# A change to a kernel

A Trainium2 kernel in raw Bass. Each change is traced through the code before it is run; then its result is given, and at the end why.

## The inputs

From the reference program:

~~~python
D_MODEL = 1024
BATCH = 1
SEQ = 256
DEPTH = 2
DEC_BATCH = 1
DEC_SEQ = 256
PAST_LEN = 128
RG_WIDTH = D_MODEL // 2
RG_BLOCKS = 8
RG_BLOCK_DIM = RG_WIDTH // RG_BLOCKS
CONV_WIDTH = 4
RG_C = 8.0
RW_HEADS = 8
RW_HEAD_DIM = (D_MODEL // 2) // RW_HEADS
RW_WIDTH = RW_HEADS * RW_HEAD_DIM
DECAY_LORA = 32
ICL_LORA = 32
GATE_LORA = 64
RW_IN = 3 * RW_WIDTH + DECAY_LORA + ICL_LORA + GATE_LORA
REC_IN = 2 * RG_WIDTH + RW_IN
RW_GN_EPS = 64e-5
ATT_HEADS = 16
ATT_KV_HEADS = 4
ATT_GROUP = ATT_HEADS // ATT_KV_HEADS
ATT_HEAD_DIM = D_MODEL // ATT_HEADS
WINDOW = 128
ATT_BLOCK = 128
KEY_SPAN = ATT_BLOCK + 2 * WINDOW
ATT_IN = (ATT_HEADS + 2 * ATT_KV_HEADS) * ATT_HEAD_DIM
N_GROUPS = 4
EXPERTS_PER_GROUP = 8
N_EXPERTS = N_GROUPS * EXPERTS_PER_GROUP
TOP_K = 2
EXPERT_FF = 512
MOE_BLOCK = 128
RMS_EPS = 1e-6
NEG_INF = -1e30
N_REC = (DEPTH + 1) // 2
N_ATT = DEPTH // 2
kernel_name = "hybrid_bidir_rglru_rwkv7_swa_hmoe"
~~~

The reference program's inputs, by name, type and shape:

~~~text
x_prompt: float32 [1, 256, 1024]
x_sample: float32 [1, 256, 1024]
norm_mix: float32 [2, 1024]
norm_ffn: float32 [2, 1024]
rec_w_in: float32 [1, 1024, 2688]
rg_conv_w: float32 [1, 4, 512]
rg_conv_b: float32 [1, 512]
rg_wa: float32 [1, 2, 8, 64, 64]
rg_ba: float32 [1, 2, 512]
rg_wx: float32 [1, 2, 8, 64, 64]
rg_bx: float32 [1, 2, 512]
rg_lambda: float32 [1, 2, 512]
rw_mu_l: float32 [1, 1664]
rw_mu_r: float32 [1, 1664]
rw_w0: float32 [1, 2, 512]
rw_w_up: float32 [1, 2, 32, 512]
rw_a0: float32 [1, 2, 512]
rw_a_up: float32 [1, 2, 32, 512]
rw_g_up: float32 [1, 64, 512]
rw_k_k: float32 [1, 512]
rw_k_a: float32 [1, 512]
rw_r_k: float32 [1, 8, 64]
rw_ln_w: float32 [1, 512]
rw_ln_b: float32 [1, 512]
rec_w_out: float32 [1, 1024, 1024]
att_w_in: float32 [1, 1024, 1536]
att_q_norm: float32 [1, 64]
att_k_norm: float32 [1, 64]
att_sink: float32 [1, 16]
att_w_out: float32 [1, 1024, 1024]
moe_wg1: float32 [2, 1024, 4]
moe_bg1: float32 [2, 4]
moe_wg2: float32 [2, 4, 1024, 8]
moe_bg2: float32 [2, 4, 8]
moe_w_gate: float32 [2, 32, 1024, 512]
moe_w_up: float32 [2, 32, 1024, 512]
moe_w_down: float32 [2, 32, 512, 1024]
~~~

## The kernel

This version passes the check below. Parts that the changes do not touch are left out, as marked.

~~~python
from contextlib import ExitStack
import numpy as np
import concourse.bass as bass
from concourse import mybir
F32 = mybir.dt.float32
U32 = mybir.dt.uint32
ALU = mybir.AluOpType
ACT = mybir.ActivationFunctionType
AX = mybir.AxisListType
P = 128
D = 1024
KC = D // P
SEQ = 256
NSEQ = 2
T = SEQ * NSEQ
TT = T // P
RG = 512
FT = RG // P
CONV = 4
HD = 64
REC_IN = 2688
NF = REC_IN // P
RW_EPS = 64e-5
RMS_EPS = 1e-6
DECAY = float(np.exp(-0.5))
# ... lines 26 to 28 left out
EXPERTS = 32
GROUPS = 4
EPG = 8
FF = 512
CAP = 64
OVER = 2 * T // CAP
SLOTS = 6
NEG = -1e30
V_MIX, V_FFN, V_CW, V_CB, V_BA, V_BX, V_LAM, V_W0, V_A0, V_KK, V_KA, V_RK, V_LNW, V_LNB, V_END = (
    0, 16, 32, 48, 52, 60, 68, 76, 84, 92, 96, 100, 104, 108, 112)
B_MUL, B_MUR, B_QK, B_END = 0, 13, 26, 28
def trunk(nc, a, y_prompt, y_sample):
    ctx = ExitStack()
    with ctx:
# ... lines 43 to 46 left out
        ring = sb("ring", [P, SLOTS, 4096])
        X = sb("X", [P, TT, D])
        hT = sb("hT", [P, KC, T])
# ... lines 50 to 53 left out
        blk = sb("blk", [P, P])
        chunkmask = sb("chunkmask", [P, 2, 4, P])
        lvlmask = sb("lvlmask", [P, 2, LEVELS, P])
        VA = sb("VA", [P, V_END])
# ... lines 58 to 64 left out
        bank = [ctx.enter_context(nc.psum_tensor(f"bank{i}", [P, 512], F32)) for i in range(8)]
        def carve(base, at, shape):
            n = int(np.prod(shape))
            v = base[:, at:at + n]
            if len(shape) == 2:
                v = v.rearrange("p (a b) -> p a b", a=shape[0])
            if len(shape) == 3:
                v = v.rearrange("p (a b c) -> p a b c", a=shape[0], b=shape[1])
            if len(shape) == 4:
                v = v.rearrange("p (a b c d) -> p a b c d", a=shape[0], b=shape[1], c=shape[2])
            return v, at + n
        AR = arena[:, :]
        at = 0
        pad, at = carve(AR, at, [2, NSEQ, SEQ + 3])
        rT, at = carve(AR, at, [FT, T])
        kT, at = carve(AR, at, [FT, T])
        vT, at = carve(AR, at, [FT, T])
        wag, at = carve(AR, at, [T])
        WA, at = carve(AR, at, [8, P])
        WX, at = carve(AR, at, [8, P])
        LUP, at = carve(AR, at, [2, RG])
        assert at <= 10764
        vrows = vT[:, 0, 0:2 * P].rearrange("p (a b) -> p a b", a=2)
        vcur = pad.rearrange("p a b c -> p (a b c)")[:, 0:T]
        yback, _ = carve(pad.rearrange("p a b c -> p (a b c)"), T, [2, 256])
# ... lines 90 to 96 left out
        rgg = mixT[:, 0:FT, :]
        xc = mixT[:, FT:, :]
        yT = mixT[:, FT:, :]
        RT = ring[:, 2:6, :].rearrange("p a b -> p (a b)")
# ... lines 101 to 122 stand in the diff
            if len(v.shape) > 1:
                v = v.rearrange(f"{' '.join(names)} -> ({' '.join(names)})")
            return v.rearrange("(n p) -> n p", p=P)
        x_loaded, vec_loaded, brow_loaded, rgw_loaded, rgw_zero, router_loaded = (
            sem(n) for n in ("x_loaded", "vec_loaded", "brow_loaded", "rgw_loaded", "rgw_zero", "router_loaded"))
        slot_loaded = [sem(f"slot{i}_loaded") for i in range(SLOTS)]
        consts_ready, vrows_turned, v_ready, pad_zero = (
            sem(n) for n in ("consts_ready", "vrows_turned", "v_ready", "pad_zero"))
# ... lines 131 to 133 left out
        gemm_done, gemm_out, pad_free, mixed_in, wag_act = (
            sem(n) for n in ("gemm_done", "gemm_out", "pad_free", "mixed_in", "wag_act"))
        sg_free, sp_ready, lam_ready = sem("sg_free"), sem("sp_ready"), sem("lam_ready")
        rg_exp, rg_q, rg_sqrt, gelu_in, gelu_tanh, gelu_ready, rg_done = (
            sem(n) for n in ("rg_exp", "rg_q", "rg_sqrt", "gelu_in", "gelu_tanh", "gelu_ready", "rg_done"))
        kk_raw, kk_sq, kk_ready = sem("kk_raw"), sem("kk_sq"), sem("kk_ready")
# ... lines 140 to 150 left out
        slot = [ring[:, s, :] for s in range(SLOTS)]
        def first_chunks(t, d):
            return [2 * b + (1 if d else 0) for b in range(NSEQ)]
        def y_chunks(ft, cs):
            return yT[:, bass.ds(ft, 1), :].rearrange("p a b -> p (a b)").rearrange(
                "p (b c t) -> p b c t", b=NSEQ, c=2)[:, :, cs, :]
        XU = [0, 8, 16, 24]
        NORM_COL = [V_MIX, V_FFN, V_MIX + KC, V_FFN + KC]
        def act_norm(act, j):
# ... lines 160 to 163 left out
            for t in range(TT):
                ins = nc.scalar.activation(xn[:, t, :], X[:, t, :], ACT.Square, accum_out=ssq[:, t:t + 1])
            ins.then_inc(ssq_ready, 1)
            act.wait_ge(ssq_ready, j + 1)
            nc.scalar.activation(rstd[:, :], ssq[:, :], ACT.Sqrt, scale=1.0 / D, bias=eps_rms).then_inc(rms_ready, 1)
        def dve_norm(dve, step, j):
            dve.wait_ge(rms_ready, j + 1)
            step(nc.vector.reciprocal(rstd[:, :], rstd[:, :]))
# ... lines 172 to 182 left out
        def act_hT(act, j):
            for c in range(KC):
                act.wait_ge(hT_raw, KC * j + c + 1)
                nc.scalar.activation(hT[:, c, :], bank[c % 2][:, :], ACT.Copy,
                                     scale=VA[:, NORM_COL[j] + c:NORM_COL[j] + c + 1]).then_inc(hT_ready, 1)
        eps_rms = small[:, 60:61]
        eps_gn = small[:, 61:62]
        c0 = small[:, 0:13]
        sp8 = small[:, 13:21]
        nsp8 = small[:, 21:29]
# ... lines 193 to 202 stand in the diff
        onehot, at = carve(AR, at, [2, TT, CAP])
        xg, at = carve(AR, at, [2, KC, CAP])
        hT2, at = carve(AR, at, [2, FF // P, CAP])
        sg, at = carve(AR, at, [2, FF])
        hb, at = carve(AR, at, [2, FF])
        ob, at = carve(AR, at, [2, 512])
        rows, at = carve(AR, at, [4, D])
        lg, at = carve(AR, at, [TT, 36])
        goh, at = carve(AR, at, [TT, GROUPS])
        gex, at = carve(AR, at, [TT, GROUPS])
        fine, at = carve(AR, at, [TT, GROUPS, EPG])
        fsel, at = carve(AR, at, [TT, EPG])
        eoh, at = carve(AR, at, [2, TT, EPG])
        E12, at = carve(AR, at, [2, TT, EXPERTS])
        Eany, at = carve(AR, at, [TT, EXPERTS])
        rank, at = carve(AR, at, [TT, EXPERTS])
        key, at = carve(AR, at, [EXPERTS + 2, TT])
        mg, at = carve(AR, at, [8, TT])
        dest_f, at = carve(AR, at, [2, TT])
        wtok, at = carve(AR, at, [2, TT])
        wall, at = carve(AR, at, [EXPERTS, TT])
        extra, at = carve(AR, at, [EXPERTS])
        before, at = carve(AR, at, [EXPERTS])
        over_e, at = carve(AR, at, [OVER])
        over_at, at = carve(AR, at, [OVER])
        over_tmp = rows[:, 1, 0:OVER * EXPERTS].rearrange("p (k e) -> p k e", k=OVER)
        assert at <= 10764, at
# ... lines 230 to 232 left out
        iota64 = sb("iota64", [P, CAP])
# ... lines 234 to 236 left out
        expert_rows = [nc.dram_tensor(f"expert_rows{l}", (EXPERTS * CAP, D), F32).ap() for l in range(2)]
        iota_ready, bb_raw, tables_ready = sem("iota_ready"), sem("bb_raw"), sem("tables_ready")
        lg_done, g_shift, g_exp, f_shift, f_exp, choice_ready, rank_done, route_ready = (
            sem(n) for n in ("lg_done", "g_shift", "g_exp", "f_shift", "f_exp", "choice_ready", "rank_done", "route_ready"))
        moe = [dict((n, sem(n)) for n in (
            "onehot_ready", "xg_raw", "xg_ready", "gu_done", "sg_ready", "hb_ready", "h_turned", "hT_out", "down_done",
# ... lines 243 to 245 left out
        over = [dict((n, sem(f"over_{n}{l}")) for n in (
            "loaded0", "loaded1", "loaded2", "onehot", "xg_raw", "xg", "gu", "sg", "hb", "turned", "hT", "down", "ob",
# ... lines 248 to 251 left out
        def ge(eng, s, v):
            if not (isinstance(v, int) and v <= 0):
# ... lines 254 to 258 left out
        def sp_moe(sp, l):
            m = moe[l]
            def pair(i):
                for par in range(2):
                    e = 2 * i + par
                    for k, name in enumerate(("moe_w_gate", "moe_w_up", "moe_w_down")):
                        s = (N0[l] + 3 * par + k) % SLOTS
                        if isinstance(i, int):
# ... lines 267 to 270 left out
                        src = a[name][l, bass.ds(e, 1)].rearrange("a (c p) f -> p (a c) f", p=P)
# ... lines 272 to 275 left out
        def act_moe(act, l):
# ... lines 277 to 281 left out
            def pair(i):
                for par in range(2):
                    e = 2 * i + par
                    act.wait_ge(m["gu_done"], EXPERTS * l + e + 1)
                    nc.scalar.activation(sg[0:CAP, par, :], bank[par][0:CAP, :], ACT.Silu).then_inc(m["sg_ready"], 1)
# ... lines 287 to 293 left out
                    for h in range(2):
                        act.dma_start(expert_rows[l][bass.ds(e * CAP, CAP), h * 512:(h + 1) * 512],
                                      ob[h * CAP:(h + 1) * CAP, par, :]).then_inc(ob_stored[par], 16)
            pairs(act, pair)
            act_over(act, l)
        def dve_first(step, out, x, m, n):
            step(nc.vector.tensor_reduce(m, x, AX.X, ALU.max))
            step(nc.vector.tensor_tensor(out, x, m.unsqueeze(2).to_broadcast([P, TT, n]), ALU.is_equal))
            step(nc.vector.tensor_tensor(out, out, tie[:, 0:n].unsqueeze(1).to_broadcast([P, TT, n]), ALU.mult))
            step(nc.vector.tensor_reduce(mg[:, 7, :], out, AX.X, ALU.max))
            step(nc.vector.tensor_tensor(out, out, mg[:, 7, :].unsqueeze(2).to_broadcast([P, TT, n]), ALU.is_equal))
        def dve_moe(dve, step, l):
# ... lines 306 to 309 left out
            step(nc.vector.tensor_tensor(lg, bank[2][:, 0:144].rearrange("p (t e) -> p t e", t=TT),
                                         bb[:, b:b + 36].unsqueeze(1).to_broadcast([P, TT, 36]), ALU.add))
            dve_first(step, goh, lg[:, :, 0:GROUPS], mg[:, 0, :], GROUPS)
            nc.vector.tensor_tensor(gex, lg[:, :, 0:GROUPS], mg[:, 0, :].unsqueeze(2).to_broadcast([P, TT, GROUPS]),
                                    ALU.subtract).then_inc(g_shift, 1)
            step(nc.vector.tensor_tensor(fine, lg[:, :, GROUPS:].rearrange("p t (g e) -> p t g e", g=GROUPS),
                                         goh.unsqueeze(3).to_broadcast([P, TT, GROUPS, EPG]), ALU.mult))
            step(nc.vector.tensor_reduce(fsel, fine.rearrange("p t g e -> p t e g"), AX.X, ALU.add))
# ... lines 318 to 321 left out
            for k in range(2):
                step(nc.vector.tensor_tensor(E12[:, k, :, :].rearrange("p t (g e) -> p t g e", g=GROUPS),
                                             goh.unsqueeze(3).to_broadcast([P, TT, GROUPS, EPG]),
                                             eoh[:, k, :, :].unsqueeze(2).to_broadcast([P, TT, GROUPS, EPG]), ALU.mult))
            nc.vector.tensor_tensor(Eany, E12[:, 0, :, :], E12[:, 1, :, :], ALU.add).then_inc(choice_ready, 1)
            dve.wait_ge(g_exp, l + 1)
            step(nc.vector.tensor_reduce(mg[:, 4, :], gex, AX.X, ALU.add))
            step(nc.vector.reciprocal(mg[:, 4, :], mg[:, 4, :]))
            dve.wait_ge(f_exp, l + 1)
            step(nc.vector.tensor_scalar(mg[:, 5, :], mg[:, 3, :], 1.0, None, ALU.add))
# ... lines 332 to 351 stand in the diff
            step(nc.vector.tensor_reduce(over_e, over_tmp, AX.X, ALU.add))
            step(nc.vector.tensor_tensor(over_tmp, over_tmp, extra.unsqueeze(1).to_broadcast([P, OVER, EXPERTS]), ALU.mult))
            step(nc.vector.tensor_reduce(over_at, over_tmp, AX.X, ALU.add))
            step(nc.vector.tensor_tensor(over_at, iota64[:, 0:OVER], over_at, ALU.subtract))
            step(nc.vector.tensor_scalar(over_at, over_at, 1.0, float(CAP), ALU.add, ALU.mult))
            step(nc.vector.tensor_scalar(over_e, over_e, float(EXPERTS - 1), None, ALU.min))
            step(nc.vector.tensor_copy(over_i[:, 0:OVER], over_e))
            step(nc.vector.tensor_copy(over_i[:, OVER:OVER + 1], before[:, EXPERTS - 1:EXPERTS]))
            for k in range(2):
                step(nc.vector.scalar_tensor_tensor(for_key, rank, float(CAP), E12[:, k, :, :], ALU.is_lt, ALU.mult))
                step(nc.vector.tensor_reduce(mg[:, 6, :], for_key, AX.X, ALU.add))
                step(nc.vector.tensor_tensor(wtok[:, k, :], wtok[:, k, :], mg[:, 6, :], ALU.mult))
            step(nc.vector.tensor_scalar(rank, rank, float(CAP - 1), None, ALU.min))
            for k in range(2):
                step(nc.vector.tensor_tensor(for_key, rank, ebase[:, :].unsqueeze(1).to_broadcast([P, TT, EXPERTS]), ALU.add))
                step(nc.vector.tensor_tensor(for_key, for_key, E12[:, k, :, :], ALU.mult))
# ... lines 368 to 385 stand in the diff
                    dve.wait_ge(m["sg_ready"], EXPERTS * l + e + 1)
                    nc.vector.tensor_tensor(hb[0:CAP, par, :], sg[0:CAP, par, :], bank[par][CAP:2 * CAP, :],
                                            ALU.mult).then_inc(m["hb_ready"], 1)
                    build(e + 2, par)
                    gathered(e + 1, 1 - par)
            pairs(dve, pair)
            dve_over(dve, l, gcol)
# ... lines 393 to 399 left out
        def pool_moe(pool, l):
            pool.wait_ge(route_ready, l + 1)
# ... lines 402 to 404 left out
            for k in range(2):
                for t in range(TT):
# ... lines 407 to 409 left out
                    nc.gpsimd.indirect_dma_start(rows[:, i % 4, :], None, expert_rows[l][:, :],
                                                 bass.IndirectOffsetOnAxis(ap=dest[:, i:i + 1], axis=0)
                                                 ).then_inc(rows_loaded[i % 4], 16)
        def pe_moe(pe, l):
# ... lines 414 to 424 left out
            for t in range(TT):
                o = bank[3][:, t * EXPERTS:(t + 1) * EXPERTS]
                mm = nc.tensor.matmul(o, chunkmask[:, 0, 0, :], Eany[:, t, :], start=True, stop=(t == 0))
                for b in range(t):
                    mm = nc.tensor.matmul(o, ones[:, :], Eany[:, b, :], start=False, stop=(b == t - 1))
            for t in range(TT):
                mm = nc.tensor.matmul(bank[3][:, TT * EXPERTS:(TT + 1) * EXPERTS], ones[:, :], Eany[:, t, :],
                                      start=(t == 0), stop=(t == TT - 1))
            mm.then_inc(rank_done, 1)
            def gather(e, par):
                pe.wait_ge(m["onehot_ready"], (EXPERTS + 2) * l + e + 1)
                for c in range(KC):
                    for t in range(TT):
# ... lines 438 to 444 stand in the diff
                    e = 2 * i + par
                    n0 = N0[l] + 3 * par
                    W = [slot[(n0 + k) % SLOTS] for k in range(3)]
                    loaded = lambda k: pe.wait_ge(slot_loaded[(n0 + k) % SLOTS], 16 * ((n0 + k) // SLOTS + 1) + 16 * i)
                    pe.wait_ge(m["xg_ready"], (EXPERTS + 1) * l + e + 1)
                    loaded(0)
                    loaded(1)
                    for c in range(KC):
                        for k in range(2):
                            mm = nc.tensor.matmul(bank[par][k * CAP:(k + 1) * CAP, :], xg[:, par, c, :],
# ... lines 455 to 458 left out
                    for f in range(4):
                        mm = nc.tensor.matmul(bank[4 + par][:, f * CAP:(f + 1) * CAP], hb[0:CAP, par, f * P:(f + 1) * P],
                                              ident[0:CAP, 0:CAP], start=True, stop=True)
# ... lines 462 to 465 left out
                    for f in range(4):
                        for h in range(2):
                            mm = nc.tensor.matmul(bank[6 + par][h * CAP:(h + 1) * CAP, :], hT2[:, par, f, :],
# ... lines 469 to 473 left out
        def further(eng, l, body):
            eng.wait_ge(route_ready, l + 1)
# ... lines 476 to 479 left out
        def sp_over(sp, l):
            o = over[l]
            sp.wait_ge(moe[l]["down_done"], EXPERTS * (l + 1))
            def block_(k):
                e = sp.value_load(over_i[0:1, bass.ds(k, 1)], min_val=0, max_val=EXPERTS - 1)
                for j, name in enumerate(("moe_w_gate", "moe_w_up", "moe_w_down")):
                    src = a[name][l, bass.ds(e, 1)].rearrange("a (c p) f -> p (a c) f", p=P)
# ... lines 487 to 492 left out
        over_oT = rows[0:CAP, 0, 0:TT * P]
        def act_over(act, l):
            o = over[l]
            def block_(k):
                act.wait_ge(o["gu"], k + 1)
                nc.scalar.activation(sg[0:CAP, 0, :], bank[0][0:CAP, :], ACT.Silu).then_inc(o["sg"], 1)
# ... lines 499 to 501 left out
                nc.scalar.activation(over_oT, bank[5][0:CAP, :], ACT.Copy).then_inc(o["hT"], 1)
                act.wait_ge(o["down"], k + 2)
                for h in range(2):
                    nc.scalar.activation(ob[0:CAP, h, :], bank[6 + h][0:CAP, :], ACT.Copy).then_inc(o["ob"], 1)
# ... lines 506 to 508 left out
        def dve_over(dve, l, gcol):
            o = over[l]
            def block_(k):
                e = dve.value_load(over_i[0:1, bass.ds(k, 1)], min_val=0, max_val=EXPERTS - 1)
                kk_ = mg[:, 0, :]
                nc.vector.tensor_scalar(kk_, key[:, bass.ds(e, 1), :].rearrange("p a t -> p (a t)"),
                                        over_at[:, bass.ds(k, 1)], None, ALU.subtract).then_inc(o["step"], 1)
                nc.vector.tensor_copy(mg[:, 1, :], wall[:, bass.ds(e, 1), :].rearrange("p a t -> p (a t)")
                                      ).then_inc(o["step"], 1)
                dve.wait_ge(o["step"], 2 * k + 2)
                nc.vector.tensor_tensor(onehot[:, 0, :, :], iota64[:, :].unsqueeze(1).to_broadcast([P, TT, CAP]),
                                        kk_.unsqueeze(2).to_broadcast([P, TT, CAP]), ALU.is_equal).then_inc(o["onehot"], 1)
                dve.wait_ge(o["xg_raw"], k + 1)
                nc.vector.tensor_tensor(xg[:, 0, :, :], bank[2][:, :].rearrange("p (c s) -> p c s", c=KC),
                                        gcol, ALU.mult).then_inc(o["xg"], 1)
# ... lines 524 to 536 left out
        def pe_over(pe, l):
            o = over[l]
            def block_(k):
                pe.wait_ge(o["onehot"], k + 1)
# ... lines 541 to 544 left out
                mm.then_inc(o["xg_raw"], 1)
                pe.wait_ge(o["xg"], k + 1)
# ... lines 547 to 579 left out
        at = 0
        qT, at = carve(AR, at, [HEADS // 2, T])
        KD, at = carve(AR, at, [KVH, T])
        Vt, at = carve(AR, at, [TT, KVH * HD])
        pT, at = carve(AR, at, [2, 8, P])
        dist, at = carve(AR, at, [2, SEQ])
# ... lines 586 to 619 left out
        def pe_att(pe):
            pe_turn_norm(pe, 2)
            pe.wait_ge(hT_ready, KC * 3)
            def ss(i):
# ... lines 624 to 626 left out
                nc.tensor.matmul(bank[6 + i % 2][:, :], blk[:, :], sqb[:, i % 2, :], start=True, stop=True).then_inc(att_ss, 1)
# ... lines 628 to 715 left out
        def act_att(act):
            for i in range(10):
# ... lines 718 to 722 left out
                nc.scalar.activation(sqb[:, i % 2, :], src, ACT.Square).then_inc(att_sq, 1)
# ... lines 724 to 759 left out
        def dve_att(dve, step):
# ... lines 761 to 780 left out
            for w in range(NU + 2):
# ... lines 782 to 808 left out
                if w >= 2:
# ... lines 810 to 815 left out
                    nc.vector.tensor_tensor(ob_att[:, t % 2, j * 256:(j + 1) * 256].rearrange("p (h d) -> p h d", h=4),
                                            bank[6 + par][:, 0:256].rearrange("p (h d) -> p h d", h=4),
                                            s_[:, 5, :].unsqueeze(2).to_broadcast([P, 4, HD]), ALU.mult).then_inc(o_ready, 1)
# ... lines 819 to 918 left out
        def _(pool):
            n = [0]
            def step(ins):
                n[0] += 1
                ins.then_inc(pool_step, 1)
                pool.wait_ge(pool_step, n[0])
# ... lines 925 to 936 left out
            for d in range(2):
                sgn = 1 - 2 * d
                for k in range(4):
                    ins = nc.gpsimd.affine_select(out=chunkmask[:, d, k, :], in_=ones[:, :],
                                                  compare_op=ALU.is_ge if k % 2 else ALU.is_gt,
                                                  fill=0.0, base=0, pattern=[[sgn, P]], channel_multiplier=-sgn)
                for l in range(LEVELS):
# ... lines 944 to 947 left out
                    step(nc.gpsimd.affine_select(out=v, in_=ones[:, :].rearrange("p (q h r) -> p q h r", q=nq, h=2)[:, :, d, :],
                                                 compare_op=ALU.is_ge, fill=0.0, base=-low,
                                                 pattern=[[-2 * B, nq], [0, B]], channel_multiplier=1))
                    step(nc.gpsimd.affine_select(out=v, in_=v, compare_op=ALU.is_ge, fill=0.0, base=high,
                                                 pattern=[[2 * B, nq], [0, B]], channel_multiplier=-1))
            nc.gpsimd.memset(small[:, 56:57], 0.0).then_inc(consts_ready, 1)
            t2 = pad.rearrange("p a b c -> p (a b c)")
            for ft in range(FT):
                if ft == 0:
                    pool.wait_ge(gemm_out, 8)
# ... lines 958 to 965 left out
            def copy_values(ft):
                nc.gpsimd.tensor_copy(vcur, vT[:, bass.ds(ft, 1), :].rearrange("p a b -> p (a b)")).then_inc(vcur_ready, 1)
# ... lines 968 to 973 left out
            pool.wait_ge(gemm_done, G_UNIT)
# ... lines 975 to 984 left out
        def _(act):
            for name, r in (("norm_mix", V_MIX), ("norm_ffn", V_FFN), ("rg_conv_w", V_CW), ("rg_conv_b", V_CB),
                            ("rg_ba", V_BA), ("rg_bx", V_BX), ("rg_lambda", V_LAM), ("rw_w0", V_W0), ("rw_a0", V_A0),
                            ("rw_k_k", V_KK), ("rw_k_a", V_KA), ("rw_r_k", V_RK), ("rw_ln_w", V_LNW),
# ... lines 989 to 1001 left out
            def step(ins):
                n[0] += 1
                ins.then_inc(act_step, 1)
                act.wait_ge(act_step, n[0])
            act.wait_ge(v_ready, 2)
            step(nc.scalar.activation(lt[:, 0:8], VA[:, V_LAM:V_LAM + 8], ACT.Abs))
# ... lines 1008 to 1010 left out
            for f in range(NF):
                act.wait_ge(gemm_done, f + 1)
                src = bank[2 + f % 4][:, :]
                if 4 <= f < 8:
                    nc.scalar.activation(rgg[:, f - 4, :], src, ACT.Copy).then_inc(gemm_out, 1)
                    continue
                if j == 0:
                    act.wait_ge(pad_zero, 1)
                if j >= 2:
                    act.wait_ge(pad_free, j - 1)
# ... lines 1021 to 1026 stand in the diff
            g = G_RG
            for ft in range(FT):
                for d in range(2):
                    for w, b in enumerate((V_BA, V_BX)):
                        act.wait_ge(gemm_done, g + 1)
                        c = b + d * FT + ft
                        nc.scalar.activation(gates[:, d, ft, w * T:(w + 1) * T], bank[2 + g % 4][:, :], ACT.Sigmoid,
                                             bias=VA[:, c:c + 1]).then_inc(gemm_out, 1)
                        g += 1
            for u in range(8):
                ft, d = u // 2, u % 2
                act.wait_ge(gemm_done, g + 1)
                if u >= 2:
                    act.wait_ge(sg_free, u - 1)
                c = V_W0 + d * FT + ft
                nc.scalar.activation(tmpA[:, u % 2, :], bank[2 + g % 4][:, :], ACT.Sigmoid,
                                     bias=VA[:, c:c + 1]).then_inc(gemm_out, 1)
                act.wait_ge(gemm_done, g + 2)
                c = V_A0 + d * FT + ft
                nc.scalar.activation(asg[:, u, :], bank[2 + (g + 1) % 4][:, :], ACT.Sigmoid,
                                     bias=VA[:, c:c + 1]).then_inc(gemm_out, 1)
                g += 2
            t2 = pad.rearrange("p a b c -> p (a b c)")
            for ft in range(FT):
                act.wait_ge(gelu_in, ft + 1)
                v = t2[:, (ft % 2) * 512:(ft % 2) * 512 + 512]
                nc.scalar.activation(v, v, ACT.Tanh, scale=float(np.sqrt(2 / np.pi))).then_inc(gelu_tanh, 1)
            act.wait_ge(sp_ready, 1)
            for d in range(2):
                for ft in range(FT):
                    c = d * FT + ft
                    r = gates[:, d, ft, 0:T]
                    if d == 0:
                        act.wait_ge(sg_free, 8)
                    else:
                        act.wait_ge(rg_done, ft + 1)
                    step(nc.scalar.activation(q4[:, ft, :], r, ACT.Tanh, scale=sp8[:, c:c + 1]))
                    nc.scalar.activation(r, r, ACT.Exp, scale=nsp8[:, c:c + 1]).then_inc(rg_exp, 1)
                for ft in range(FT):
# ... lines 1066 to 1079 stand in the diff
                    ins = nc.scalar.activation(
                        E2[:, k, :, :].rearrange("p a b -> p (a b)"),
                        P0[:, bass.ds(2 * ft + d, 1), :, :].rearrange("p u a b -> p (u a b)"),
                        ACT.Exp, scale=(1 if k else -1) * DECAY)
                ins.then_inc(exp_ready, 1)
            def chain_copies(ft, d):
# ... lines 1086 to 1091 left out
                for s in range(2):
# ... lines 1093 to 1104 left out
                    src = bank[7][:, 0:256]
                    if d == 0:
                        ins = nc.scalar.activation(y_chunks(ft, s), src.rearrange("p (b t) -> p b t", b=NSEQ), ACT.Copy)
                    else:
# ... lines 1109 to 1115 stand in the diff
                for d in range(2):
                    chain_copies(ft, d)
                    exp_factors(ft + 1, d)
            chain_copies(FT - 1, 0)
            chain_copies(FT - 1, 1)
            for ft in range(FT):
                act.wait_ge(gn_c, ft + 1)
                nc.scalar.activation(e2[:, 0:T], yT[:, ft, :], ACT.Square).then_inc(gn_sq, 1)
                act.wait_ge(gn_var, ft + 1)
                nc.scalar.activation(e2[:, T:2 * T], bank[1][:, :], ACT.Sqrt, scale=1.0 / HD,
# ... lines 1126 to 1128 left out
        def _(dve):
            n = [0]
            def step(ins):
                n[0] += 1
                ins.then_inc(dve_step, 1)
                dve.wait_ge(dve_step, n[0])
            nc.vector.memset(pad, 0.0).then_inc(pad_zero, 1)
            dve.wait_ge(vrows_turned, 1)
            nc.vector.tensor_copy(VA[:, :], bank[6][:, 0:V_END]).then_inc(v_ready, 1)
# ... lines 1138 to 1142 left out
            nc.vector.tensor_scalar(one_ka[:, :], VA[:, V_KA:V_KA + FT], -1.0, 1.0, ALU.mult, ALU.add)
# ... lines 1144 to 1147 left out
            step(nc.vector.reciprocal(u, u))
            step(nc.vector.scalar_tensor_tensor(ln, ln, 1e-30, u, ALU.add, ALU.mult))
            step(nc.vector.tensor_tensor(ln, ln, x, ALU.mult))
            step(nc.vector.tensor_scalar(u, VA[:, V_LAM:V_LAM + 8], -1.0, 0.0, ALU.mult, ALU.max))
# ... lines 1152 to 1155 left out
            for f in range(NF):
                if 4 <= f < 8:
                    continue
                dve.wait_ge(gemm_out, f + 1)
                row_ = pad[:, j % 2, :, :]
                if f < 4:
                    y = xc[:, f, :].rearrange("p (s t) -> p s t", s=NSEQ)
                    step(nc.vector.tensor_scalar(y, row_[:, :, 0:SEQ], VA[:, V_CW + f:V_CW + f + 1],
                                                 VA[:, V_CB + f:V_CB + f + 1], ALU.mult, ALU.add))
                    for k in range(1, CONV):
                        c = V_CW + k * FT + f
                        ins = nc.vector.scalar_tensor_tensor(y, row_[:, :, k:k + SEQ], VA[:, c:c + 1], y,
# ... lines 1168 to 1171 left out
                else:
                    m = f - 8
                    y = (wag if m == 12 else (rT, kT, vT)[m // 4][:, m % 4, :]).rearrange("p (s t) -> p s t", s=NSEQ)
                    step(nc.vector.tensor_scalar(y, row_[:, :, 2:2 + SEQ], c0[:, m:m + 1], None, ALU.mult))
                    step(nc.vector.scalar_tensor_tensor(y, row_[:, :, 1:1 + SEQ], VB[:, B_MUL + m:B_MUL + m + 1], y,
                                                        ALU.mult, ALU.add))
# ... lines 1178 to 1187 stand in the diff
            for u in range(8):
                dve.wait_ge(gemm_out, G_UNIT + 2 * u + 1)
                for c in range(TT):
                    ins = nc.vector.tensor_tensor_scan(P0[:, u, c, 1:P + 1], ones[:, :], tmpA[:, u % 2, c * P:(c + 1) * P],
                                                       0.0, ALU.mult, ALU.add)
                ins.then_inc(sg_free, 1)
                dve.wait_ge(sg_free, u + 1)
                step(nc.vector.tensor_copy(pm[:, u, :], P0[:, u, :, P // 2]))
                step(nc.vector.tensor_tensor(P0[:, u, :, :], P0[:, u, :, :],
                                             pm[:, u, :].unsqueeze(2).to_broadcast([P, TT, P + 1]), ALU.subtract))
            for d in range(2):
                for ft in range(FT):
                    dve.wait_ge(rg_exp, d * FT + ft + 1)
                    q, t1, aa = q4[:, ft, :], tmpB, gates[:, d, ft, 0:T]
# ... lines 1202 to 1204 left out
                for ft in range(FT):
                    q, aa, ii = q4[:, ft, :], gates[:, d, ft, 0:T], gates[:, d, ft, T:2 * T]
# ... lines 1207 to 1218 left out
            for ft in range(FT):
                h0, h1 = gates[:, 0, ft, T:2 * T], gates[:, 1, ft, T:2 * T]
                dve.wait_ge(rg_done, 2 * FT)
                step(nc.vector.tensor_tensor(h0, h0, h1, ALU.add))
# ... lines 1223 to 1236 stand in the diff
            def unit_views(ft, d):
                tile = lambda t, k=None: m3(t[:, bass.ds(ft if k is None else k, 1), :].rearrange("p a b -> p (a b)"))
                col = lambda t, c: t[:, bass.ds(ft + c, 1)]
                return tile, col, BKt[d][:, 0, :, :], BKt[d][:, 1, :, :], ARt[d][:, :, 0, :], ARt[d][:, :, 1, :]
            def prep_keys(ft, d):
# ... lines 1242 to 1244 left out
                nc.vector.tensor_scalar(Kt, rate, col(VA, V_KA), col(one_ka, 0), ALU.mult, ALU.add).then_inc(loop_step, 1)
                dve.wait_ge(loop_step, n + 1)
                nc.vector.tensor_tensor(Kt, Kt, tile(kT), ALU.mult).then_inc(loop_step, 1)
# ... lines 1248 to 1253 left out
                nc.vector.tensor_tensor(Bt, rate, tile(kk), ALU.mult).then_inc(loop_step, 1)
                dve.wait_ge(loop_step, n + 4)
            def prep_factors(ft, d):
# ... lines 1257 to 1262 left out
                nc.vector.scalar_tensor_tensor(At, tile(kk), -1.0, excl, ALU.mult, ALU.mult)
# ... lines 1264 to 1269 left out
                if d == 1:
                    nc.vector.scalar_tensor_tensor(tile(kT), tile(rT), col(VA, V_RK), m3(ksum), ALU.mult,
                                                   ALU.mult).then_inc(loop_step, 1)
                    dve.wait_ge(loop_step, LOOP_STEPS * ft + 9)
            def masks_and_inverse(ft, d, nxt):
# ... lines 1275 to 1277 left out
                four = lambda v: v.unsqueeze(1).to_broadcast([P, 4, P])
# ... lines 1279 to 1282 left out
                for l in range(LEVELS):
                    if l == 0:
                        dve.wait_ge(m_out, 8 * u + 8)
                        nc.vector.tensor_tensor(Tt[:, :, 1, :], M[:, :, 0, :],
                                                lvlmask[:, 1 - d, 0, :].unsqueeze(1).to_broadcast([P, 8, P]),
# ... lines 1288 to 1312 left out
                    if nxt is not None and l == 3:
                        dve.wait_ge(ys_out, 3 * u + 1)
                        prep_keys(*nxt)
                    if nxt is not None and l == 4:
# ... lines 1317 to 1325 left out
            for ft in range(FT):
# ... lines 1327 to 1330 left out
                t1, t2 = ARt[0].rearrange("p a b c -> p (a b c)")[:, 0:T], ARt[0].rearrange("p a b c -> p (a b c)")[:, T:2 * T]
                step(nc.vector.tensor_tensor(t1, bank[2][:, :], vT[:, ft, :], ALU.mult))
                dve.wait_ge(gn_sqrt, ft + 1)
                step(nc.vector.reciprocal(t2, e2[:, T:2 * T]))
                step(nc.vector.tensor_tensor(y, y, t2, ALU.mult))
                step(nc.vector.tensor_scalar(y, y, VA[:, V_LNW + ft:V_LNW + ft + 1], VA[:, V_LNB + ft:V_LNB + ft + 1],
# ... lines 1337 to 1348 left out
        def _(pe):
# ... lines 1350 to 1354 left out
            def out_bank(g):
                if g >= 4:
                    pe.wait_ge(gemm_out, g - 3)
                return bank[2 + g % 4][:, :]
            pe.wait_ge(hT_ready, KC)
            for f in range(NF):
                n = f // 4
                w = min(512, REC_IN - 512 * n)
                W = slot[n][:, 0:KC * w].rearrange("p (c f) -> p c f", c=KC)
                if f % 4 == 0:
                    pe.wait_ge(slot_loaded[n], 16)
                o = out_bank(f)
# ... lines 1367 to 1375 stand in the diff
                    for W in (WA, WX):
                        nc.tensor.matmul(out_bank(g), W[:, d * FT + ft, :], xc[:, ft, :], start=True, stop=True).then_inc(gemm_done, 1)
                        g += 1
            pe.wait_ge(wag_act, 2)
            for u in range(8):
                ft, d = u // 2, u % 2
                for lo in (0, 32):
                    nc.tensor.matmul(out_bank(g), LUP[lo:lo + 32, d, ft * P:(ft + 1) * P], wag[lo:lo + 32, :],
# ... lines 1384 to 1393 stand in the diff
                if d == 0:
                    pe.wait_ge(vcur_ready, ft + 1)
                    for c in range(TT):
# ... lines 1397 to 1451 left out
            def products_and_inverse(ft, d, last):
                u = 2 * ft + d
                first = isinstance(u, int) and u == 0
# ... lines 1455 to 1527 left out
            for ft in range(FT):
                if ft:
                    pe.wait_ge(gn_out, ft)
                nc.tensor.matmul(bank[0][:, :], blk[:, :], yT[:, ft, :], start=True, stop=True).then_inc(gn_mean, 1)
# ... lines 1532 to 1535 left out
                nc.tensor.matmul(bank[1][:, :], blk[:, :], e2[:, 0:T], start=True, stop=True).then_inc(gn_var, 1)
# ... lines 1537 to 1566 left out
~~~

## The check

Each version is built for the chip and then run in the instruction-level simulator with its race detector on. The run must end, and the outputs must be finite and agree with the reference within bounds. A version can fail by a data race, a semaphore race, a deadlock, NaN or inf, wrong values, a read of memory that it has not written, or a refusal by the build. The simulator fills memory that was never written with NaN and refuses most reads of bytes that still belong to an earlier tile.

## Change 1, to the kernel above

~~~diff
--- before.py
+++ after.py
@@ -101,22 +101,27 @@
         P0, at = carve(RT, 0, [8, TT, P + 1])
         at0 = at
         gates, at = carve(RT, at0, [2, FT, 2 * T])
-        q4, at = carve(RT, at, [FT, T])
-        tmpA, at = carve(RT, at, [2, T])
-        tmpB, at = carve(RT, at, [T])
-        assert at <= 16384
-        kk, at = carve(RT, at0, [FT, T])
-        E2, at = carve(RT, at, [2, TT, P + 1])
+        at1 = at
+        E2, at = carve(RT, at1, [2, TT, P + 1])
         ksum, at = carve(RT, at, [T])
+        kk, end = carve(RT, 16384 - FT * T, [FT, T])
+        assert at <= 16384 - FT * T and 3 * 4096 + KC * (REC_IN - 5 * 512) <= 16384 - FT * T
+        R01 = ring[:, 0:2, :].rearrange("p a b -> p (a b)")
+        q4, at = carve(R01, 0, [FT, T])
+        tmpA, at = carve(R01, at, [2, T])
+        tmpB, at = carve(R01, at, [T])
+        ksq, at = carve(R01, at, [FT, T])
+        kinv, at = carve(R01, at, [FT, T])
+        assert at <= 8192
         ARt, BKt, Mb, Tb = [], [], [], []
-        for base, at in ((RT, at), (ring[:, 0:2, :].rearrange("p a b -> p (a b)"), 0)):
+        for base, at in ((RT, at0), (R01, 0)):
             for buf, shape in ((ARt, [TT, 2, P]),
                                (BKt, [2, TT, P]),
                                (Mb, [8, 4, P]),
                                (Tb, [8, 2, P])):
                 v, at = carve(base, at, shape)
                 buf.append(v)
-            assert at <= 16384, at
+            assert at - (at0 if base is RT else 0) <= 8192 and at1 - at0 == 8192
         def row(name):
             v = a[name]
             names = "abcdefg"[:len(v.shape)]
@@ -193,10 +198,9 @@
         lt = small[:, 29:53]
         pm = sb("pm", [P, 8, TT])
         one_ka = sb("one_ka", [P, FT])
-        G_RG = NF
+        G_KK = NF
+        G_RG = G_KK + FT
         G_UNIT = G_RG + 16
-        G_KK = G_UNIT + 16
-        G_END = G_KK + FT
         one_col = ones[:, 0:1]
         LOOP_STEPS = 9
         at = 0
@@ -332,20 +336,33 @@
             step(nc.vector.reciprocal(mg[:, 5, :], mg[:, 5, :]))
             step(nc.vector.tensor_tensor(wtok[:, 0, :], mg[:, 5, :], mg[:, 4, :], ALU.mult))
             step(nc.vector.tensor_tensor(wtok[:, 1, :], wtok[:, 0, :], mg[:, 3, :], ALU.mult))
+            gcol = VA[:, NORM_COL[1 + 2 * l]:NORM_COL[1 + 2 * l] + KC].unsqueeze(2).to_broadcast([P, KC, CAP])
+            def build(e, par):
+                k = key[:, e, :] if isinstance(e, int) else key[:, bass.ds(e, 1), :].rearrange("p a t -> p (a t)")
+                nc.vector.tensor_tensor(onehot[:, par, :, :], iota64[:, :].unsqueeze(1).to_broadcast([P, TT, CAP]),
+                                        k.unsqueeze(2).to_broadcast([P, TT, CAP]), ALU.is_equal).then_inc(m["onehot_ready"], 1)
+            def gathered(e, par):
+                dve.wait_ge(m["xg_raw"], (EXPERTS + 1) * l + e + 1)
+                nc.vector.tensor_tensor(xg[:, par, :, :], bank[2 + par][:, :].rearrange("p (c s) -> p c s", c=KC),
+                                        gcol, ALU.mult).then_inc(m["xg_ready"], 1)
+            step(nc.vector.memset(key, -1.0))
             dve.wait_ge(rank_done, l + 1)
+            for_key = fine.rearrange("p t g e -> p t (g e)")
+            step(nc.vector.scalar_tensor_tensor(for_key, bank[3][:, 0:TT * EXPERTS].rearrange("p (t e) -> p t e", t=TT),
+                                                1.0, Eany, ALU.add, ALU.mult))
+            step(nc.vector.tensor_scalar(key[:, 0:EXPERTS, :], for_key.rearrange("p t e -> p e t"), -1.0, None, ALU.add))
+            build(0, 0)
             step(nc.vector.tensor_copy(rank, bank[3][:, 0:TT * EXPERTS].rearrange("p (t e) -> p t e", t=TT)))
-            step(nc.vector.memset(key, -1.0))
-            for_key = fine.rearrange("p t g e -> p t (g e)")
-            step(nc.vector.scalar_tensor_tensor(for_key, rank, 1.0, Eany, ALU.add, ALU.mult))
-            step(nc.vector.tensor_scalar(key[:, 0:EXPERTS, :], for_key.rearrange("p t e -> p e t"), -1.0, None, ALU.add))
+            step(nc.vector.tensor_copy(before, bank[3][:, TT * EXPERTS:(TT + 1) * EXPERTS]))
+            build(1, 1)
+            gathered(0, 0)
             wv = wall.rearrange("p e t -> p t e")
             step(nc.vector.tensor_tensor(wv, E12[:, 0, :, :], wtok[:, 0, :].unsqueeze(2).to_broadcast([P, TT, EXPERTS]), ALU.mult))
             step(nc.vector.tensor_tensor(for_key, E12[:, 1, :, :], wtok[:, 1, :].unsqueeze(2).to_broadcast([P, TT, EXPERTS]), ALU.mult))
             step(nc.vector.tensor_tensor(wv, wv, for_key, ALU.add))
             step(nc.vector.memset(extra, 0.0))
-            cnt = bank[3][:, TT * EXPERTS:(TT + 1) * EXPERTS]
             for b in range(1, T // CAP):
-                step(nc.vector.scalar_tensor_tensor(extra, cnt, float(b * CAP), extra, ALU.is_gt, ALU.add))
+                step(nc.vector.scalar_tensor_tensor(extra, before, float(b * CAP), extra, ALU.is_gt, ALU.add))
             step(nc.vector.tensor_tensor_scan(before, ones[:, 0:EXPERTS], extra, 0.0, ALU.mult, ALU.add))
             step(nc.vector.tensor_tensor(over_tmp, before.unsqueeze(1).to_broadcast([P, OVER, EXPERTS]),
                                          iota64[:, 0:OVER].unsqueeze(2).to_broadcast([P, OVER, EXPERTS]), ALU.is_le))
@@ -368,18 +385,6 @@
                 step(nc.vector.tensor_reduce(dest_f[:, k, :], for_key, AX.X, ALU.add))
             nc.vector.tensor_copy(dest[:, :], dest_f.rearrange("p k t -> p (k t)")).then_inc(route_ready, 1)
             dve.wait_ge(route_ready, l + 1)
-            gcol = VA[:, NORM_COL[1 + 2 * l]:NORM_COL[1 + 2 * l] + KC].unsqueeze(2).to_broadcast([P, KC, CAP])
-            def build(e, par):
-                k = key[:, e, :] if isinstance(e, int) else key[:, bass.ds(e, 1), :].rearrange("p a t -> p (a t)")
-                nc.vector.tensor_tensor(onehot[:, par, :, :], iota64[:, :].unsqueeze(1).to_broadcast([P, TT, CAP]),
-                                        k.unsqueeze(2).to_broadcast([P, TT, CAP]), ALU.is_equal).then_inc(m["onehot_ready"], 1)
-            def gathered(e, par):
-                dve.wait_ge(m["xg_raw"], (EXPERTS + 1) * l + e + 1)
-                nc.vector.tensor_tensor(xg[:, par, :, :], bank[2 + par][:, :].rearrange("p (c s) -> p c s", c=KC),
-                                        gcol, ALU.mult).then_inc(m["xg_ready"], 1)
-            build(0, 0)
-            build(1, 1)
-            gathered(0, 0)
             def pair(i):
                 for par in range(2):
                     e = 2 * i + par
@@ -438,7 +443,6 @@
                         mm = nc.tensor.matmul(bank[2 + par][:, c * CAP:(c + 1) * CAP], xn[:, t, c * P:(c + 1) * P],
                                               onehot[:, par, t, :], start=(t == 0), stop=(t == TT - 1))
                 mm.then_inc(m["xg_raw"], 1)
-            pe.wait_ge(route_ready, l + 1)
             gather(0, 0)
             def pair(i):
                 for par in range(2):
@@ -1021,6 +1025,13 @@
                 nc.scalar.activation(pad[:, j % 2, :, 2:2 + SEQ], src.rearrange("p (s t) -> p s t", s=NSEQ),
                                      ACT.Copy).then_inc(gemm_out, 1)
                 j += 1
+                if f == NF - 2:
+                    for ft in range(FT):
+                        act.wait_ge(kk_raw, ft + 1)
+                        nc.scalar.activation(ksq[:, ft, :], kk[:, ft, :], ACT.Square).then_inc(kk_sq, 1)
+            for ft in range(FT):
+                act.wait_ge(gemm_done, G_KK + ft + 1)
+                nc.scalar.activation(kinv[:, ft, :], bank[2 + (G_KK + ft) % 4][:, :], ACT.Sqrt).then_inc(gemm_out, 1)
             act.wait_ge(mixed_in, NF - 8)
             nc.scalar.activation(wag[64:128], wag[64:128], ACT.Sigmoid).then_inc(wag_act, 1)
             nc.scalar.activation(wag[0:32], wag[0:32], ACT.Tanh).then_inc(wag_act, 1)
@@ -1066,14 +1077,6 @@
                     act.wait_ge(rg_q, d * FT + ft + 1)
                     nc.scalar.activation(q4[:, ft, :], q4[:, ft, :], ACT.Sqrt).then_inc(rg_sqrt, 1)
             e2 = E2.rearrange("p a b c -> p (a b c)")
-            for ft in range(FT):
-                act.wait_ge(kk_raw, ft + 1)
-                if ft:
-                    act.wait_ge(kk_ready, ft)
-                nc.scalar.activation(e2[:, 0:T], kk[:, ft, :], ACT.Square).then_inc(kk_sq, 1)
-                act.wait_ge(gemm_done, g + 1)
-                nc.scalar.activation(e2[:, T:2 * T], bank[2 + g % 4][:, :], ACT.Sqrt).then_inc(gemm_out, 1)
-                g += 1
             def exp_factors(ft, d):
                 act.wait_ge(prep_ready, 2 * ft + d + 1)
                 for k in range(2):
@@ -1109,7 +1112,7 @@
                         act.wait_ge(y_added, 2 * ft + 1)
                         ins = nc.scalar.activation(yback[:, s, :], src, ACT.Copy)
                     ins.then_inc(ys_out, 1)
-            act.wait_ge(kk_ready, FT)
+            act.wait_ge(sg_free, 8)
             exp_factors(0, 0)
             exp_factors(0, 1)
             with act.Fori(0, FT - 1) as ft:
@@ -1178,10 +1181,19 @@
                     nc.vector.scalar_tensor_tensor(y, row_[:, :, 3:3 + SEQ], VB[:, B_MUR + m:B_MUR + m + 1], y,
                                                    ALU.mult, ALU.add).then_inc(pad_free, 1)
                     dve.wait_ge(pad_free, j + 1)
+                    if m == 7:
+                        for ft in range(FT):
+                            nc.vector.tensor_scalar(kk[:, ft, :], kT[:, ft, :], VA[:, V_KK + ft:V_KK + ft + 1], None,
+                                                    ALU.mult).then_inc(kk_raw, 1)
                     if m == 12:
                         step(nc.vector.tensor_copy(small[:, 62:63], wag[:, T - 1:T]))
                         nc.vector.memset(small[:, 63:64], 0.0).then_inc(mixed_in, NF - 8)
                 j += 1
+            dve.wait_ge(gemm_out, G_KK + FT)
+            step(nc.vector.tensor_scalar(kinv, kinv, 1e-12, None, ALU.max))
+            step(nc.vector.reciprocal(kinv, kinv))
+            dve.wait_ge(kk_raw, FT)
+            nc.vector.tensor_tensor(kk, kk, kinv, ALU.mult).then_inc(kk_ready, 1)
             dve.wait_ge(consts_ready, 1)
             dve.wait_ge(gemm_out, G_RG)
             step(nc.vector.memset(P0[:, :, :, 0:1], 0.0))
@@ -1223,14 +1235,7 @@
                 dve.wait_ge(gelu_ready, ft + 1)
                 step(nc.vector.tensor_tensor(mixT[:, ft, :], h0, rgg[:, ft, :], ALU.mult))
             e2 = E2.rearrange("p a b c -> p (a b c)")
-            for ft in range(FT):
-                nc.vector.tensor_scalar(kk[:, ft, :], kT[:, ft, :], VA[:, V_KK + ft:V_KK + ft + 1], None,
-                                        ALU.mult).then_inc(kk_raw, 1)
-                dve.wait_ge(gemm_out, G_KK + ft + 1)
-                step(nc.vector.tensor_scalar(e2[:, T:2 * T], e2[:, T:2 * T], 1e-12, None, ALU.max))
-                step(nc.vector.reciprocal(e2[:, T:2 * T], e2[:, T:2 * T]))
-                nc.vector.tensor_tensor(kk[:, ft, :], kk[:, ft, :], e2[:, T:2 * T], ALU.mult).then_inc(kk_ready, 1)
-            dve.wait_ge(kk_ready, FT)
+            dve.wait_ge(kk_ready, 1)
             nc.vector.memset(small[:, 59:60], 0.0).then_inc(prep_ready, 1)
             m3 = lambda v: v.rearrange("p (c t) -> p c t", c=TT)
             EP, EN = E2[:, 0, :, :], E2[:, 1, :, :]
@@ -1367,9 +1372,13 @@
                 for c in range(KC):
                     mm = nc.tensor.matmul(o, W[:, c, (f % 4) * P:(f % 4 + 1) * P], hT[:, c, :], start=(c == 0), stop=(c == KC - 1))
                 mm.then_inc(gemm_done, 1)
-            g = G_RG
+            g = G_KK
+            pe.wait_ge(consts_ready, 1)
+            for ft in range(FT):
+                pe.wait_ge(kk_sq, ft + 1)
+                nc.tensor.matmul(out_bank(g), blk[:, :], ksq[:, ft, :], start=True, stop=True).then_inc(gemm_done, 1)
+                g += 1
             pe.wait_ge(rgw_loaded, 16 * 11)
-            pe.wait_ge(consts_ready, 1)
             pe.wait_ge(pad_free, FT)
             for ft in range(FT):
                 for d in range(2):
@@ -1384,10 +1393,6 @@
                                      start=True, stop=True).then_inc(gemm_done, 1)
                     g += 1
             e2 = E2.rearrange("p a b c -> p (a b c)")
-            for ft in range(FT):
-                pe.wait_ge(kk_sq, ft + 1)
-                nc.tensor.matmul(out_bank(g), blk[:, :], e2[:, 0:T], start=True, stop=True).then_inc(gemm_done, 1)
-                g += 1
             pe.wait_ge(gemm_out, g)
             def turn(ft, d):
                 u = 2 * ft + d
~~~

### Trace

1. The diff in order.
- Layout: `gates` stays at `at0`; `E2` and `ksum` move to `at1`, and `kk` to the end of RT. `q4`, `tmpA`, `tmpB` and new `ksq`, `kinv` go into R01 (slots 0, 1). The first AR/BK/M/T set starts at `at0`.
- Numbering: `G_KK = NF`, `G_RG = G_KK + FT`; `G_END` is gone.
- MoE, DVE: `build` and `gathered` are defined earlier; `memset(key)` moves before `rank_done`; the key comes straight from bank 3; counts are copied into `before`; expert 0 and 1 one-hots and `gathered(0, 0)` move ahead of the rest of routing.
- MoE, PE: the `route_ready` wait before `gather(0, 0)` is removed.
- ACT: squares at f = 19, then four Sqrt into `kinv`; the old kk loop goes; `kk_ready, FT` becomes `sg_free, 8`.
- DVE: raw kk at m = 7, the normalisation after the mix loop, one `kk_ready`.
- PE: four kk matmuls now precede the RG ones.

2. Layout in floats. P0 is 8·4·129 = 4128, so `at0` = 4128. `gates` takes 8192, so `at1` = 12320. E2 is 1032, to 13352; ksum ends at 13864. kk covers 14336 to 16384. The weight term is 12288 + 8·128 = 13312. Both are at most 14336. R01: q4 to 2048, tmpA to 3072, tmpB to 3584, ksq to 5632, kinv to 7680. One buffer set is 1024 + 1024 + 4096 + 2048 = 8192, ending at 12320 in RT and 8192 in R01. Every assertion holds.

3. Does early kk overwrite projection weights? RT offset 12288 is slot 5, whose block n = 5 has w = 128 and reads 1024 columns, to 13312. kk begins at 14336, so neither the matmul for f = 20 nor that block's destination reaches it.

4. Do ksq and kinv overwrite slots 0 and 1 too soon? ksq is written on ACT after `act.wait_ge(gemm_done, 20)` for f = 19. Slots 0 and 1 serve f = 0 to 7, finished by then. tmpA and q4 come later on the same queue; DVE's tmpB follows `gemm_out`. Closed.

5. Early kk data. At m = 7, j is past the fourth kT chunk, and `dve.wait_ge(pad_free, j + 1)` confirms its last write. DVE then issues four multiplies, each incrementing `kk_raw`. ACT waits for 1 to 4 and squares `kk[:, ft, :]`. Could this lock up? DVE reaches f = 15 needing only `gemm_out` 16, which ACT posted before f = 19. No cycle.

6. PE counters and banks. g = 21 uses bank 3 and waits `gemm_out` 18, which means f = 17, the earlier user of bank 3, is drained. g = 24 uses bank 2 and waits 21. RG starts at g = 25, bank 3, waiting 22, which is the first `kinv` Sqrt. ACT posts 21 + 4 + 16 + 16 = 57 in program order; PE's final `gemm_out, g` asks for 57. Units start at G_UNIT = 41, and DVE waits `G_UNIT + 2 * u + 1` = 42 to 56. Everything agrees. `blk` is protected by `consts_ready`, moved ahead of its first read.

7. Does DVE read kinv complete? It waits `gemm_out, G_KK + FT` = 25, exactly the fourth Sqrt. That also implies `kk_sq` 4 through PE, so overwriting kk cannot race with ACT's squares. The max and reciprocal are stepped, `kk_raw, FT` covers the raw products, and the last multiply posts `kk_ready`. The Trainium skill says a same-engine read after write needs a wait; `dve.wait_ge(kk_ready, 1)` precedes prep.

8. Overlays in the chunk loop. Set 0 now fills exactly the gates range; set 1 covers q4, tmpA, tmpB, ksq, kinv. Is any user left over? DVE's last gates reads are stepped `mixT` products after `rg_done` 8; q4 passed through `rg_sqrt`; ksq was read by PE before `gemm_done` 25. The `prep_ready` memset comes after all of these and after `kk_ready`, and starts ACT's `exp_factors(0, 0)`.

9. Replacing ACT's `kk_ready, FT`. Does `sg_free, 8` alone cover P0, whose centring follows `sg_free`? No, but `exp_factors(0, 0)` waits `prep_ready` 1, issued after those steps, before touching P0 or E2. E2 overlaps weights only below 13312, and ACT has seen `gemm_done` 21. Closed by `prep_ready`.

10. Group-norm phase and later loads. E2 is now in slot 5 and `ARt[0]` in slot 3; formerly E2 was in slot 3 and `ARt[0]` straddled slots 3 and 4. The waits for refilling these slots are left out. No unsafe refill is shown.

11. MoE bank 3. The key step reads one PSUM tensor and `Eany` in SBUF, a legal operand pair. `rank_done` also follows `Eany` through `choice_ready`. Could gather(1, 1) overwrite bank 3 under the later copies? It waits `onehot_ready` 2, posted by `build(1, 1)`, which DVE issues only after the stepped `rank` and `before` copies. gather(0, 0) writes bank 2, whose logits DVE consumed in a stepped add. While it runs DVE reads bank 3, a different bank, so the collision rule is met.

12. Key and one-hot. memset, for_key and key are each stepped, so `build(0, 0)` sees finished data; columns 32 and 33 remain −1. `fine` is overwritten only after the key step. iota64 is read earlier, but no wait stood between the old and new places, so any iota wait lies in the omitted head. key sits beside `Eany` and `rank` in the arena, after earlier users.

13. Does `before` as counts spoil overflow? `extra` compares `before` with 64, 128 up to 448; only then does the stepped scan overwrite `before`. The values match the old `cnt` form.

14. PE without `route_ready`. gather(0, 0) needs `onehot_ready` 34l + 1. DVE's `gathered(0, 0)` waits `xg_raw` 33l + 1, which PE gives without anything further from DVE. PE may then run expert 0 up to `hb_ready` while DVE finishes routing, whose scratch `over_tmp` is in `rows`, disjoint from `sg`, `ob` and `hT2`. Pool and the overflow blocks keep their own `route_ready` waits. No cycle and no shared bytes.

15. Weighing. No fault appears in the printed lines. The riskiest new access is the early gather beside DVE's bank 3 reads, closed by `onehot_ready` 2 following the stepped copies. Next is the kk reuse of slot 5, closed by the 14336 offset. What remains is the unprinted slot-refill gating and any omitted use of the moved views or `G_END`. The forecast is that the version passes.

Verdict before the run: it passes the check (chance of passing: 80 in 100).

### Result

The version passed the check.

## Why change 1 passed

A near version deadlocked:

~~~text
DeadlockException: Deadlock detected!
simulate(): machine quiescent with 20 timeline(s) still parked — deadlock:
  core 0 I-2714: parked on SemWait { wait: SyncWait { sync_type: semaphore, id: 188, ant_name: Some("xg_raw"), wait_mode: sem_ge_imm, wait_value: Some(1), wait_reg: None }, receive_overhead_ns: 7 }
  core 0 I-475: parked on SemWait { wait: SyncWait { sync_type: semaphore, id: 186, ant_name: Some("route_ready"), wait_mode: sem_ge_imm, wait_value: Some(1), wait_reg: None }, receive_overhead_ns: 8 }
[cut]
~~~

From that version to this one:

~~~diff
--- before.py
+++ after.py
@@ -444,5 +444,4 @@
                                               onehot[:, par, t, :], start=(t == 0), stop=(t == TT - 1))
                 mm.then_inc(m["xg_raw"], 1)
-            pe.wait_ge(route_ready, l + 1)
             gather(0, 0)
             def pair(i):
~~~

The new order puts a two-way handshake inside the routing arithmetic. The Vector queue runs `build(0, 0)`, `build(1, 1)` and then `gathered(0, 0)`, which blocks on `dve.wait_ge(m["xg_raw"], (EXPERTS + 1) * l + e + 1)`. Only far below does it post `route_ready`, on the copy into `dest`. In this version PE's `gather(0, 0)` needs only `onehot_ready` 34l + 1, already posted by `build(0, 0)`, so it supplies `xg_raw` 33l + 1 and Vector goes on.

The near version still has `pe.wait_ge(route_ready, l + 1)` in front of `gather(0, 0)`. At l = 0 PE waits for `route_ready` 1, which Vector posts after its wait for `xg_raw` 1, which PE posts after its own wait: a cycle on every schedule. The message shows waits on both semaphores of the cycle, I-2714 parked on `xg_raw` value 1 and I-475 on `route_ready` value 1. It names no engine; I-2714 is likely the Vector wait, and I-475 likely Pool's, though PE and the overflow code also wait for `route_ready`. The removed line is the only difference.

The deciding rule comes from the code: a wait must not precede the increment that its own producer needs. `onehot_ready` still orders the one-hot data, and its second increment follows the stepped bank 3 copies, so `gather(1, 1)` cannot overwrite them early.

The trace in hindsight. The forecast was right. Step 14 decided it: `xg_raw` 33l + 1 comes "without anything further from DVE", which holds only because the `route_ready` wait is gone. Recounted: the `gemm_out` total 57, unit waits 42 to 56, `kk` at 14336 against weights ending at 13312, sets of 8192, `onehot_ready` 34l + 1. One clause is false as written: step 12 says that no wait stood between the old and new places of `build(0, 0)`, but `dve.wait_ge(route_ready, l + 1)` and the waits inside `step` stood there. They wait only for Vector's own increments, and the write of `iota64` is stepped earlier still, so none of them guarded it and the step's conclusion holds. Step 10 rested on left-out refill waits, step 12 partly on the left-out head of `dve_moe`, and step 11 on an unprinted `choice_ready` wait on PE. For the simulator, the pass settles the doubts of step 15 on slot refills and on other uses of the moved views or `G_END`; on the chip they are not run. Step 15 ranked the bank 3 reads as riskiest, while the near version failed on the handshake.

To carry over. When a consumer's wait such as `gathered(0, 0)` moves ahead of a semaphore post on the same queue, check that the engine feeding it no longer waits for that later post before it produces.
